# Decoder step with retention, gated recurrence, feed-forward and routed experts

A Trainium2 kernel in raw Bass, and a series of changes to it. Each change is traced through the code, then its result is given.

The kernel runs a retention layer, a dense feed-forward layer, a gated recurrent layer and a top-two mixture of eight experts over 256 prompt tokens and 8 sample tokens. The five engines run separate programs, ordered by counting semaphores: `bank_full` and `bank_free` pass each PSUM bank between the tensor engine and its readers before the expert part, and `piece_used` returns weight slots of `ring` to the loading queue. In the expert part each expert takes up to 96 tokens per round, and `rounds` is read at run time from `nri`. For every 512-column chunk the tensor engine computes gate and up products, the scalar engine applies `Silu`, the vector engine multiplies into `hide`, and the tensor engine accumulates the down product in banks 4 and 5. The result goes through `y_out` to `y_scr`, from which the pool engine gathers each token's two rows through `rowi`.

## The inputs

The reference program's inputs, by name, type and shape:

~~~text
x_prompt: float32 [1, 256, 1024]
x_sample: float32 [8, 1, 1024]
state_retention: float32 [1, 8, 4, 256, 512]
state_hgrn: float32 [1, 8, 8, 128, 128]
norm_mix_g: float32 [2, 1024]
norm_ffn_g: float32 [2, 1024]
final_norm_g: float32 [1024]
ret_w_in: float32 [1, 1024, 6144]
ret_gn_g: float32 [1, 2048]
ret_w_out: float32 [1, 2048, 1024]
hg_w_in: float32 [1, 1024, 4096]
hg_lb_param: float32 [2, 1024]
hg_norm_g: float32 [1, 1024]
hg_w_out: float32 [1, 1024, 1024]
ffn_w_gate: float32 [1, 1024, 2816]
ffn_w_up: float32 [1, 1024, 2816]
ffn_w_down: float32 [1, 2816, 1024]
moe_router: float32 [1, 1024, 8]
moe_w_gate: float32 [1, 8, 1024, 3584]
moe_w_up: float32 [1, 8, 1024, 3584]
moe_w_down: float32 [1, 8, 3584, 1024]
~~~

## The kernel

This version passes the check below. Parts that the changes do not touch are left out, as marked.

~~~python
from contextlib import ExitStack
import numpy as np
import concourse.bass as bass
from concourse import mybir
ALU = mybir.AluOpType
ACT = mybir.ActivationFunctionType
F32 = mybir.dt.float32
I32 = mybir.dt.int32
U32 = mybir.dt.uint32
AX = mybir.AxisListType
P = 128
D = 1024
KD = D // P
NP_ = 256
NS = 8
NT = NP_ + NS
PAST = 2048
RH, RDK, RDV = 4, 256, 512
HH = 8
FF = 2816
FT = FF // P
NE, FE = 8, 3584
C = 96
ROUNDS = -(-NT // C)
CHUNK = 64
NEPS, GEPS = 1e-6, 1e-5
PIECE = 4096
RING = 7
DRING = 5
EP = 3 * (FE // 512)
UNITS = 4
CONST = {}
# ... lines 33 to 38 left out
NCONST = _at
def constants():
    c = np.zeros((P, NCONST), np.float32)
    def put(name, v):
        a, b = CONST[name]
        c[:v.shape[0], a:b] = v.reshape(v.shape[0], -1)
# ... lines 45 to 85 left out
GAMMA = [float(np.float32(1.0 - 2.0 ** (-5 - h))) for h in range(RH)]
VEC = {"mix": 0, "ffn": 16, "gn": 32, "hgn": 48, "lb": 56}
NVEC = 72
# ... lines 89 to 97 left out
    def tile(kind, i):
        nonlocal n
        add(((kind, i), n % 4))
        n += 1
# ... lines 102 to 173 left out
def hybrid_step(nc, ins, outs):
    FILL, BANKS = fills()
    with ExitStack() as ctx:
        def sb(name, shape, dt=F32):
            return ctx.enter_context(nc.sbuf_tensor(name, shape, dt))
        def sem(name):
            return ctx.enter_context(nc.semaphore(name))
        ring = sb("ring", [P, RING * PIECE])
        AW = 14256
# ... lines 183 to 191 left out
        ps = ctx.enter_context(nc.psum_tensor("ps", [P, 8, 512], F32))
        def piece(s):
            return ring[:, s * PIECE:(s + 1) * PIECE]
        def cc(name):
            a, b = CONST[name]
            return cst[:, a:b]
# ... lines 198 to 206 left out
        def part(tensor, a, *shape):
            n = int(np.prod(shape))
            v = tensor[:, a:a + n]
            if len(shape) == 2:
                return v.rearrange("p (a b) -> p a b", a=shape[0])
            if len(shape) == 3:
                return v.rearrange("p (a b c) -> p a b c", a=shape[0], b=shape[1])
            return v
# ... lines 215 to 228 left out
        unit = part(ring, scratch, UNITS, 1536)
        s_out = part(ring, scratch + UNITS * 1536, 2, 1024)
        ksmp = part(small, 0, 8, 8)
        hid = part(arena, 0, FT, NT)
# ... lines 233 to 260 left out
        RB = 10784
# ... lines 262 to 271 left out
        r1 = part(arena, RB + 288, 3, 8)
        reff = part(arena, RB + 312, 3, ROUNDS * 8 + 8)
        wab = part(arena, RB + 440, 3, 4)
        va = part(arena, RB + 452, 2, 3)
        vt = part(arena, RB + 458, 2, 3)
        rowf = part(arena, RB + 464, 2, 3)
        rowi = arena[:, RB + 470:RB + 476].bitcast(U32).rearrange("p (a b) -> p a b", a=2)
        nrf = part(arena, RB + 476, 4)
        nri = arena[:, RB + 480:RB + 481].bitcast(I32)
        red3 = part(arena, RB + 484, 3)
        fsum = part(arena, RB + 488, 3)
        frs = part(arena, RB + 492, 3)
        ya = part(ring, 0, 3, D)
        yb = part(ring, 3072, 3, D)
        yf = part(ring, 6144, 3, D)
        ysq = part(ring, 9216, D)
        v_scr = nc.dram_tensor("v_scr", (NS, 2048), F32)
        i_scr = nc.dram_tensor("i_scr", (NS, D), F32)
        y_scr = nc.dram_tensor("y_scr", (ROUNDS * NE * C, D), F32)
        s_x = sem("tokens_loaded")
        s_c = sem("constants_loaded")
        s_v = sem("vectors_loaded")
        bank_full = [sem(f"bank_full{b}") for b in range(8)]
        bank_free = [sem(f"bank_free{b}") for b in range(8)]
        arrived = [sem(f"piece_arrived{s}") for s in range(DRING)]
        moe_arrived = [sem(f"expert_piece_arrived{s}") for s in range(RING)]
        piece_used = sem("piece_used")
        lb_in = sem("bound_shifted")
        lb_exp = sem("bound_exponentials")
        squares = sem("squares")
        h_ready = sem("h_ready")
        dve_step = sem("dve_step")
        act_step = sem("act_step")
        qk_ready = sem("qk_rotated")
        sq_summed = sem("squares_summed")
        pad_ok = sem("pad_rows_cleared")
        e_in = sem("softmax_shifted")
        fin_in = sem("combined")
        fin_mean = sem("final_mean")
        v_stored = sem("v_stored")
        s_store = [sem(f"ret_state_stored{j}") for j in range(2)]
        unit_s = [sem(f"unit_state_in{j}") for j in range(UNITS)]
        unit_v = [sem(f"unit_v_in{j}") for j in range(UNITS)]
        unit_new = sem("unit_updated")
        unit_pe = sem("unit_multiplied")
        unit_out = [sem(f"unit_stored{j}") for j in range(UNITS)]
        sq_ok = sem("o_squares")
        r8_ok = sem("row_rstd_ready")
        o_ok = sem("o_ready")
        f_ok = sem("forget_ready")
        logf_ok = sem("logf_ready")
        i_stored = sem("i_stored")
        lev_sub = sem("level_exponents")
        lev_exp = sem("level_exp")
        lev_x = sem("level_operands")
        hs_store = sem("hgrn_state_stored")
        hu_in = [sem(f"hunit_state_in{j}") for j in range(2)]
        hu_i = [sem(f"hunit_i_in{j}") for j in range(2)]
        hu_new = sem("hunit_updated")
        hu_pe = sem("hunit_multiplied")
        hu_out = [sem(f"hunit_stored{j}") for j in range(2)]
        rt_in = sem("router_loaded")
        e_ok = sem("softmax_exp")
        mask_ok = sem("choice_ready")
        route_ok = sem("routing_ready")
        sel_ok = sem("selection_ready")
        xg_full = sem("gathered")
        xe_ok = sem("expert_x_ready")
        gate_ok = sem("expert_silu_ready")
        hide_ok = sem("expert_hidden_ready")
        y_free = sem("expert_y_copied")
        y_store = sem("expert_y_stored")
        zero_ok = sem("zeros_ready")
        zero_stored = sem("zeros_stored")
        all_stored = sem("all_y_stored")
        ya_in = sem("rows_gathered")
        fin_sq = sem("final_squares")
        fin_std = sem("final_std")
        fin_ok = sem("final_ready")
        out_done = sem("outputs_stored")
        def bank(name, parts=P):
            return ps[0:parts, FILL[name][0], :]
        def filled(eng, name):
            b, k = FILL[name]
            eng.wait_ge(bank_full[b], k + 1)
        def frees(ins, name):
            ins.then_inc(bank_free[FILL[name][0]], 1)
        def freed(eng, name):
            b, k = FILL[name]
            eng.wait_ge(bank_free[b], k + 1)
        rwi = ins["ret_w_in"][0].rearrange("(k p) n -> p k n", p=P)
        rwo = ins["ret_w_out"][0].rearrange("(k p) n -> p k n", p=P)
        fwg = ins["ffn_w_gate"][0].rearrange("(k p) n -> p k n", p=P)
        fwu = ins["ffn_w_up"][0].rearrange("(k p) n -> p k n", p=P)
        fwd = ins["ffn_w_down"][0].rearrange("(k p) n -> p k n", p=P)
        hwi = ins["hg_w_in"][0].rearrange("(k p) n -> p k n", p=P)
        hwo = ins["hg_w_out"][0].rearrange("(k p) n -> p k n", p=P)
        dense = []
        for j in range(12):
# ... lines 371 to 379 left out
        HG_ORDER = (1, 0, 2, 3)
# ... lines 381 to 386 left out
        NDENSE = len(dense)
# ... lines 388 to 404 left out
        NCH = FE // 512
        epieces = []
        for c in range(NCH + 1):
            if c < NCH:
                epieces += [("g", c), ("u", c)]
            if c:
                epieces.append(("d", c - 1))
        assert len(epieces) == EP and EP % RING == 0
        epos = {name: t for t, name in enumerate(epieces)}
        def moe_source(e, kind, c):
            if kind == "d":
                return moe_d[:, bass.ds(e, 1), 4 * c:4 * c + 4, :]
            w = moe_g if kind == "g" else moe_u
            return w[:, bass.ds(e, 1), :, 512 * c:512 * c + 512]
        def moe_dest(kind, t):
            v = piece(t % RING)
            if kind == "d":
                return v.rearrange("p (e k n) -> p e k n", e=1, k=4)
            return v.rearrange("p (e k n) -> p e k n", e=1, k=8)
# ... lines 424 to 431 left out
        def _(sp):
# ... lines 433 to 447 left out
                    sp.wait_ge(piece_used, t - RING + 1)
                sp.dma_start(moe_dest(kind, t), moe_source(0, kind, c)).then_inc(moe_arrived[t % RING], 16)
            def expert(e, i):
                for t, (kind, c) in enumerate(epieces):
                    sp.wait_ge(piece_used, i * EP + (t - RING + 1))
                    sp.dma_start(moe_dest(kind, t), moe_source(e, kind, c)).then_inc(moe_arrived[t % RING], 16)
            with sp.Fori(1, NE) as e:
                expert(e, e)
            sp.wait_ge(route_ok, 1)
            rounds = sp.value_load(nri[0:1, 0:1], min_val=1, max_val=ROUNDS)
            with sp.If(rounds > 1):
                with sp.Fori(1, rounds) as r:
                    with sp.Fori(0, NE) as e:
                        expert(e, r * NE + e)
        @block.gpsimd
        def _(pool):
            def load_state(u):
                b, h = divmod(u, RH)
                if u >= UNITS:
                    pool.wait_ge(unit_pe, u - UNITS + 1)
                    pool.wait_ge(unit_out[h], 16 * b)
                pool.dma_start(unit[:, h, 0:1024].rearrange("p (k e) -> p k e", k=2), ret_in[b, h])\
                    .then_inc(unit_s[h], 16)
            for u in range(UNITS):
                load_state(u)
            nc.gpsimd.memset(s_out[:, 0, :], 0.0).then_inc(zero_ok, 1)
            pool.wait_ge(zero_ok, 1)
            nz = (ROUNDS - 1) * NE * C // P
            pool.dma_start(y_scr[NE * C:, :].rearrange("(t p) d -> p t d", p=P),
                           s_out[:, 0:1, :].to_broadcast([P, nz, D])).then_inc(zero_stored, 16)
            freed(pool, ("vtr", 14))
            freed(pool, ("vtr", 15))
            pool.dma_start(v_scr[:, :], v_smp).then_inc(v_stored, 16)
            pool.wait_ge(v_stored, 16)
            for u in range(NS * RH + 2):
                if u < NS * RH:
                    b, h = divmod(u, RH)
                    if u >= UNITS:
                        load_state(u)
                    pool.dma_start(unit[:, h, 1024:1536],
                                   v_scr[b, 512 * h:512 * h + 512].partition_broadcast(P))\
                        .then_inc(unit_v[h], 16)
                if u >= 2:
                    w = u - 2
                    b, h = divmod(w, RH)
                    pool.wait_ge(unit_new, w + 1)
                    pool.dma_start(ret_out[b, h], unit[:, h, 0:1024].rearrange("p (k e) -> p k e", k=2))\
                        .then_inc(unit_out[h], 16)
            filled(pool, ("so", 0))
            for h in range(UNITS):
                pool.wait_ge(unit_out[h], 16 * NS)
            def load_h(b):
                if b >= 2:
                    pool.wait_ge(hu_pe, b - 1)
                    pool.wait_ge(hu_out[b % 2], 16 * (b // 2))
                pool.dma_start(hunit[b % 2][:, 0, :].rearrange("p (h e) -> p h e", h=8), hg_in[b])\
                    .then_inc(hu_in[b % 2], 16)
            pool.wait_ge(s_store[0], 32)
            pool.wait_ge(s_store[1], 32)
            load_h(0)
            load_h(1)
            freed(pool, ("itr", 6))
            freed(pool, ("itr", 7))
            pool.dma_start(i_scr[:, :], i_smp).then_inc(i_stored, 16)
            pool.wait_ge(i_stored, 16)
            for b in range(NS + 1):
                if b < NS:
                    if b >= 2:
                        load_h(b)
                    pool.dma_start(hunit[b % 2][:, 1, :], i_scr[b, :].partition_broadcast(P)).then_inc(hu_i[b % 2], 16)
                if b:
                    w = b - 1
                    pool.wait_ge(hu_new, w + 1)
                    pool.dma_start(hg_out[w], hunit[w % 2][:, 0, :].rearrange("p (h e) -> p h e", h=8))\
                        .then_inc(hu_out[w % 2], 16)
            pool.wait_ge(all_stored, 1)
            for w, dst in enumerate((ya, yb)):
                for t in range(3):
                    m = P if t < 2 else NS
                    pool.indirect_dma_start(dst[0:m, t, :], None, y_scr[:, :],
                                            bass.IndirectOffsetOnAxis(ap=rowi[0:m, w, t:t + 1], axis=0))\
                        .then_inc(ya_in, 16)
        @block.scalar
        def _(act):
            A = nc.scalar
            steps = [0]
            def link(i):
                steps[0] += 1
                i.then_inc(act_step, 1)
                act.wait_ge(act_step, steps[0])
# ... lines 538 to 546 left out
            def norm(n):
                for hf_ in range(2):
                    if n:
                        freed(act, (("wo", "fd", "hw")[n - 1], 4 * hf_ + 3))
                        filled(act, (("wo", "fd", "hw")[n - 1], 7))
                    else:
                        for j in range(5):
                            freed(act, ("xt", j))
                    A.activation(hT[:, 4 * hf_:4 * hf_ + 4, :], xT[:, 4 * hf_:4 * hf_ + 4, :], ACT.Square)\
                        .then_inc(squares, 1)
                filled(act, ("ms", n))
                frees(A.activation(std[:, :], bank(("ms", n))[:, 0:NT], ACT.Sqrt, bias=eps_n), ("ms", n))
            act.wait_ge(s_c, 16)
            act.wait_ge(lb_in, 1)
            A.activation(lbt[:, 1:3, :], lbt[:, 1:3, :], ACT.Exp).then_inc(lb_exp, 1)
            norm(0)
            for i in range(16):
                filled(act, ("v", i))
                if i >= 2:
                    filled(act, ("vtr", i - 2))
                frees(A.copy(tmpT[:, i % 2, :], bank(("v", i))[:, 0:NT]), ("v", i))
            for h in range(RH):
                filled(act, ("kdt", h))
                if h >= 1:
                    filled(act, ("st", h - 1, 1))
                for st in range(2):
                    i = A.activation(kdec[:, st, :], bank(("kdt", h))[:, 256 * st:256 * st + 256], ACT.Copy,
                                     scale=dout[:, st, h:h + 1])
                frees(i, ("kdt", h))
                for j in range(2):
                    filled(act, ("o", h, j))
                    if h == 2 and j == 0:
                        act.wait_ge(v_stored, 16)
                    frees(A.copy(oT[:, 4 * h + 2 * j:4 * h + 2 * j + 2, 0:NP_],
                                 bank(("o", h, j)).rearrange("p (a t) -> p a t", a=2)), ("o", h, j))
                for j in range(2):
                    filled(act, ("st", h, j))
                    if h == 0 and j == 0:
                        act.wait_ge(zero_stored, 16)
                    if h >= 2 and j == 0:
                        act.wait_ge(s_store[h % 2], 16 * (h // 2))
                    i = A.copy(s_out[:, h % 2, 512 * j:512 * j + 512], bank(("st", h, j)))
                    frees(i, ("st", h, j))
                freed(act, ("st", h, 1))
                act.dma_start(ret_pout[h], s_out[:, h % 2, :].rearrange("p (k e) -> p k e", k=2))\
                    .then_inc(s_store[h % 2], 16)
            for i in range(16):
                filled(act, ("g", i))
                frees(A.activation(gT[:, i, :], bank(("g", i))[:, 0:NT], ACT.Silu), ("g", i))
            for h in range(RH):
                freed(act, ("mu", h))
                if h:
                    act.wait_ge(sq_summed, h)
                A.activation(sqg[:, :, :], oT[:, 4 * h:4 * h + 4, :], ACT.Square).then_inc(sq_ok, 1)
            filled(act, ("var", 0))
            frees(A.activation(std[0:8, :], bank(("var", 0), 8)[:, 0:NT], ACT.Sqrt, bias=eps_g[0:8]), ("var", 0))
            norm(1)
            for i in range(FT):
                filled(act, ("fg", i))
                if i >= 2:
                    freed(act, ("fu", i - 2))
                frees(A.activation(sg[:, i % 2, :], bank(("fg", i))[:, 0:NT], ACT.Silu), ("fg", i))
            norm(2)
            for h in range(HH):
# ... lines 611 to 640 left out
            freed(act, ("hs", 0))
            freed(act, ("hs", 1))
            act.dma_start(hg_pout, hs_out).then_inc(hs_store, 16)
            freed(act, ("hso", 0))
            for j in range(4):
                freed(act, ("ho", j))
            A.activation(hsq, oH[:, :, :], ACT.Square).then_inc(sq_ok, 1)
            filled(act, ("hvar", 0))
            frees(A.activation(std[0:8, :], bank(("hvar", 0), 8)[:, 0:NT], ACT.Sqrt, bias=eps_n[0:8]), ("hvar", 0))
            act.wait_ge(hs_store, 16)
            norm(3)
            act.dma_start(w_rt, ins["moe_router"][0].rearrange("(k p) e -> p k e", p=P)).then_inc(rt_in, 16)
            act.dma_start(gfin, ins["final_norm_g"].partition_broadcast(P)).then_inc(rt_in, 16)
            for j in range(12):
                filled(act, ("tok", j))
                src = bank(("tok", j))
                dst, t, q = (x_tok, j // 2, j % 2) if j < 6 else (h_tok, (j - 6) // 2, j % 2)
                m = P if t < 2 else NS
                if j >= 6 and t == 2:
                    act.wait_ge(pad_ok, 1)
                frees(A.copy(dst[0:m, t, 512 * q:512 * q + 512], src[0:m, :]), ("tok", j))
            act.wait_ge(e_in, 1)
            A.activation(prb, prb, ACT.Exp).then_inc(e_ok, 1)
            act.wait_ge(route_ok, 1)
            rounds = act.value_load(nri[0:1, 0:1], min_val=1, max_val=ROUNDS)
            act.sem_inc(y_free, 1)
            with act.Fori(0, rounds) as r:
                with act.Fori(0, NE) as e:
                    i = r * NE + e
                    for c in range(NCH):
                        act.wait_ge(piece_used, i * EP + (epos["g", c] + 1))
                        act.wait_ge(hide_ok, i * NCH + (1 + max(c - 1, 0)))
                        A.activation(act_g[:, c % 2, :], ps[:, c % 2, 0:4 * C], ACT.Silu).then_inc(gate_ok, 1)
                    act.wait_ge(piece_used, i * EP + EP)
                    A.copy(y_out[0:C, 0:512], ps[0:C, 4, :])
                    A.copy(y_out[0:C, 512:1024], ps[0:C, 5, :]).then_inc(y_free, 1)
                    act.wait_ge(y_free, i + 2)
                    act.dma_start(y_scr[bass.ds(i * C, C), :], y_out[0:C, :]).then_inc(y_store, 16)
                    act.wait_ge(y_store, i * 16 + 16)
            A.copy(frs[:, 0:1], red3[:, 0:1]).then_inc(all_stored, 1)
            for t in range(3):
                m = P if t < 2 else NS
                act.wait_ge(fin_in, t + 1)
                A.activation(ysq[0:m, :], yf[0:m, t, :], ACT.Square, accum_out=fsum[0:m, t:t + 1]).then_inc(fin_sq, 1)
                act.wait_ge(fin_mean, t + 1)
                A.activation(fsum[0:m, t:t + 1], fsum[0:m, t:t + 1], ACT.Sqrt).then_inc(fin_std, 1)
            for t in range(3):
                act.wait_ge(fin_ok, t + 1)
                if t < 2:
                    act.dma_start(outs["y_p"][0, P * t:P * t + P, :], yf[:, t, :]).then_inc(out_done, 16)
                else:
                    act.dma_start(outs["y_s"].rearrange("b s d -> (b s) d"), yf[0:NS, 2, :]).then_inc(out_done, 16)
            act.wait_ge(out_done, 48)
            for s_ in range(2):
                act.wait_ge(s_store[s_], 32)
                act.wait_ge(hu_out[s_], 16 * NS // 2)
            for s_ in range(UNITS):
                act.wait_ge(unit_out[s_], 16 * NS)
        @block.vector
        def _(dve):
            V = nc.vector
            steps = [0]
            def link(i):
                steps[0] += 1
                i.then_inc(dve_step, 1)
                dve.wait_ge(dve_step, steps[0])
# ... lines 707 to 717 left out
            a0, a1 = vec[:, VEC["lb"]:VEC["lb"] + 8], vec[:, VEC["lb"] + 8:VEC["lb"] + 16]
            link(V.tensor_tensor(lbt[:, 0, :], a0, a1, ALU.max))
            link(V.tensor_tensor(lbt[:, 1, :], a0, lbt[:, 0, :], ALU.subtract))
            V.tensor_tensor(lbt[:, 2, :], a1, lbt[:, 0, :], ALU.subtract).then_inc(lb_in, 1)
# ... lines 722 to 730 left out
            def norm(n, gain):
                freed(dve, ("ms", n))
                link(V.reciprocal(rstd[:, :], std[:, :]))
                filled(dve, ("ms", n))
                for k in range(KD):
                    V.scalar_tensor_tensor(out=hT[:, k, :], in0=xT[:, k, :], scalar=vec[:, gain + k:gain + k + 1],
                                           in1=rstd[:, :], op0=ALU.mult, op1=ALU.mult).then_inc(h_ready, 1)
            def residual(kind):
                for i in range(8):
                    filled(dve, (kind, i))
                    frees(V.tensor_tensor(xT[:, i, :], xT[:, i, :], bank((kind, i))[:, 0:NT], ALU.add), (kind, i))
                freed(dve, (kind, 7))
# ... lines 743 to 772 left out
            for u in range(NS * RH):
                b, h = divmod(u, RH)
                S = unit[:, h, 0:1024]
# ... lines 776 to 786 left out
            for h in range(RH):
                filled(dve, ("mu", h))
                o = oT[:, 4 * h:4 * h + 4, :]
                frees(V.tensor_tensor(o, o, bank(("mu", h))[:, 0:NT].unsqueeze(1).to_broadcast([P, 4, NT]),
                                      ALU.subtract), ("mu", h))
            freed(dve, ("var", 0))
# ... lines 793 to 825 left out
            T = [bch[:, :, c, CHUNK - 1] for c in range(4)]
# ... lines 827 to 829 left out
            def reader(l):
                return ("lv", l + 1, 3) if l <= 6 else ("cr", 1)
            def exponents(l):
                if l >= 2:
                    filled(dve, reader(l - 2))
                L = lev[l % 2]
                lc = L.rearrange("p (h c t) -> p h c t", h=8, t=CHUNK)
                tot = lambda a, b: bch[:, :, a:b, CHUNK - 1:CHUNK].to_broadcast([P, 8, b - a, CHUNK])
                if l <= 5:
                    m = 1 << l
                    n = 2048 // (2 * m)
                    bv = bcum.rearrange("p h t -> p (h t)").rearrange("p (n t) -> p n t", t=2 * m)
                    lv = L.rearrange("p (n t) -> p n t", t=2 * m)
                    mid = bv[:, :, m - 1:m].to_broadcast([P, n, m])
                    V.tensor_tensor(lv[:, :, m:], bv[:, :, m:], mid, ALU.subtract)
                    i = V.tensor_tensor(lv[:, :, 0:m], mid, bv[:, :, 0:m], ALU.subtract)
# ... lines 846 to 854 left out
                else:
                    link(V.tensor_tensor(lc, tot(0, 4), bch, ALU.subtract))
                    for c in range(3):
                        i = V.tensor_tensor(lc[:, :, c, :], lc[:, :, c, :],
                                            tots[:, c, :].unsqueeze(2).to_broadcast([P, 8, CHUNK]), ALU.add)
                i.then_inc(lev_sub, 1)
            def operands(l):
                dve.wait_ge(lev_exp, l + 1)
                L = lev[l % 2]
# ... lines 864 to 870 left out
                else:
                    L = L.rearrange("p (h t) -> p h t", h=8)
                    i = V.tensor_tensor(L, L, hk[:, :, 0:NP_], ALU.mult)
                i.then_inc(lev_x, 1)
            def choose(l):
                if l:
                    freed(dve, ("lv", l - 1, 3))
                for j in range(4):
                    filled(dve, ("lv", l, j))
                    src = bank(("lv", l, j)).rearrange("p (a t) -> p a t", a=4)
                    dst = att[:, 2 * j:2 * j + 2, :, :].rearrange("p h a t -> p (h a) t")
                    if l == 0:
                        i = V.tensor_tensor(dst, src, ident.unsqueeze(1).to_broadcast([P, 4, P]), ALU.mult)
                    else:
                        i = V.copy_predicated(dst, lvl[:, l - 1, :].unsqueeze(1).to_broadcast([P, 4, P]), src)
                    frees(i, ("lv", l, j))
            for h in range(UNITS):
# ... lines 888 to 908 left out
            for b in range(NS):
                S = hunit[b % 2][:, 0, :].rearrange("p (h e) -> p h e", h=8)
                I = hunit[b % 2][:, 1, :].rearrange("p (h e) -> p h e", h=8)
                dve.wait_ge(hu_in[b % 2], 16 * (b // 2 + 1))
                V.tensor_tensor(S, S, fsmp[:, :, b:b + 1].to_broadcast([P, 8, P]), ALU.mult)
                dve.wait_ge(hu_i[b % 2], 16 * (b // 2 + 1))
                link(V.tensor_tensor(I, I, hk[:, :, NP_ + b:NP_ + b + 1].to_broadcast([P, 8, P]), ALU.mult))
                V.tensor_tensor(S, S, I, ALU.add).then_inc(hu_new, 1)
            filled(dve, ("hso", 0))
# ... lines 918 to 938 left out
            link(V.reduce_max(red3, lg, AX.X))
            V.tensor_tensor(prb, lg, red3.unsqueeze(2).to_broadcast([P, 3, 8]), ALU.subtract).then_inc(e_in, 1)
            dve.wait_ge(e_ok, 1)
            link(V.reduce_sum(red3, prb, AX.X))
            link(V.reciprocal(fsum, red3))
            link(V.tensor_tensor(prb, prb, fsum.unsqueeze(2).to_broadcast([P, 3, 8]), ALU.mult))
            for t in range(3):
                link(V.max(m8[:, t, :], prb[:, t, :]))
                i = V.max_index(ix[:, t, :], m8[:, t, :], prb[:, t, :])
            link(i)
# ... lines 949 to 963 left out
            link(V.memset(reff, -1.0))
            for r in range(ROUNDS):
                link(V.tensor_scalar(r1, rk[:, 0:3, :], 1.0 - r * C, None, ALU.add))
                link(V.tensor_tensor(r1, r1, mm_, ALU.mult))
                link(V.tensor_scalar(reff[:, :, 8 * r:8 * r + 8], r1, -1.0, None, ALU.add))
            link(V.reduce_max(nrf[:, 0:1], rk[:, 3, :], AX.X))
            link(V.memset(nrf[:, 1:2], 1.0))
            for r in range(1, ROUNDS):
                link(V.tensor_scalar(nrf[:, 2:3], nrf[:, 0:1], float(r * C), None, ALU.is_gt))
                link(V.tensor_tensor(nrf[:, 1:2], nrf[:, 1:2], nrf[:, 2:3], ALU.add))
            link(V.tensor_copy(nri, nrf[:, 1:2]))
            for w, o in enumerate((oa, ob)):
                link(V.tensor_tensor(r1, rk[:, 0:3, :], o, ALU.mult))
                link(V.reduce_sum(va[:, w, :], r1, AX.X))
                link(V.tensor_scalar(rowf[:, w, :], ixf[:, :, w], float(C), None, ALU.mult))
                link(V.tensor_tensor(rowf[:, w, :], rowf[:, w, :], va[:, w, :], ALU.add))
                for r in range(1, ROUNDS):
                    link(V.tensor_scalar(vt[:, w, :], va[:, w, :], float(r * C), float((NE - 1) * C), ALU.is_ge,
                                         ALU.mult))
                    link(V.tensor_tensor(rowf[:, w, :], rowf[:, w, :], vt[:, w, :], ALU.add))
            V.tensor_copy(rowi, rowf).then_inc(route_ok, 1)
            def select(i):
                for t in range(3):
                    s = V.tensor_scalar(gsel[:, t, :], cc("slot"), reff[:, t, bass.ds(i, 1)], None, ALU.is_equal)
                s.then_inc(sel_ok, 1)
            dve.sem_inc(hide_ok, 1)
            select(0)
            dve.wait_ge(route_ok, 1)
            rounds = dve.value_load(nri[0:1, 0:1], min_val=1, max_val=ROUNDS)
            with dve.Fori(0, rounds) as r:
                with dve.Fori(0, NE) as e:
                    i = r * NE + e
                    dve.wait_ge(xg_full, i + 1)
                    for q in range(2):
                        V.tensor_copy(xe[:, 4 * q:4 * q + 4, :],
                                      ps[:, 6 + q, 0:4 * C].rearrange("p (a s) -> p a s", a=4)).then_inc(xe_ok, 1)
                    select(i + 1)
                    for c in range(NCH):
                        dve.wait_ge(piece_used, i * EP + (epos["u", c] + 1))
                        dve.wait_ge(gate_ok, i * NCH + (c + 1))
                        if c >= 2:
                            dve.wait_ge(piece_used, i * EP + (epos["d", c - 2] + 1))
                        V.tensor_tensor(hide[:, c % 2, :], act_g[:, c % 2, :], ps[:, 2 + c % 2, 0:4 * C], ALU.mult)\
                            .then_inc(hide_ok, 1)
            dve.wait_ge(ya_in, 96)
            for t in range(3):
                m = P if t < 2 else NS
                link(V.scalar_tensor_tensor(out=yf[0:m, t, :], in0=ya[0:m, t, :], scalar=wab[0:m, t, 0:1],
                                            in1=x_tok[0:m, t, :], op0=ALU.mult, op1=ALU.add))
                V.scalar_tensor_tensor(out=yf[0:m, t, :], in0=yb[0:m, t, :], scalar=wab[0:m, t, 1:2],
                                       in1=yf[0:m, t, :], op0=ALU.mult, op1=ALU.add).then_inc(fin_in, 1)
# ... lines 1015 to 1022 left out
        def _(pe):
            def claim(name):
                b, k = FILL[name]
                if k:
                    pe.wait_ge(bank_free[b], k)
            def close(ins, name):
                ins.then_inc(bank_full[FILL[name][0]], 1)
            def mm(out, lhsT, rhs, first=True, last=True):
                return nc.tensor.matmul(out, lhsT, rhs, start=first, stop=last)
# ... lines 1032 to 1045 left out
            def mean_square(n):
                claim(("ms", n))
                for k in range(KD):
                    if k % 4 == 0:
                        pe.wait_ge(squares, 2 * n + k // 4 + 1)
                    i = mm(bank(("ms", n))[:, 0:NT], cc("mean_d"), hT[:, k, :], k == 0, k == KD - 1)
                close(i, ("ms", n))
            def arrive(name):
                pe.wait_ge(arrived[where[name]], need[name])
            def project(name, w, n_norm=None):
                claim(name)
                for k in range(KD):
                    if n_norm is not None:
                        pe.wait_ge(h_ready, 8 * n_norm + k + 1)
                    i = mm(bank(name)[:, 0:NT], w[:, k, :], hT[:, k, :], k == 0, k == KD - 1)
                close(i, name)
            def pview(name, k, off=0, n=None):
                w = (n or PIECE // k) * k
                return piece(where[name])[:, off:off + w].rearrange("p (k n) -> p k n", k=k)
            def to_tokens(kind, src, dst):
                freed(pe, src)
                claim(dst)
                o = bank(dst)
                for a in range(2):
                    nc.tensor.transpose(o[:, P * a:P * a + P], kind[:, P * a:P * a + P], ident)
                close(nc.tensor.transpose(o[0:NS, 256:384], kind[:, NP_:NT], ident), dst)
# ... lines 1072 to 1118 left out
            def sample_unit(u):
                b, h = divmod(u, RH)
                pe.wait_ge(unit_new, u + 1)
                for e in range(4):
                    for k in range(2):
                        i = mm(bank(("so", 0))[:, NS * (4 * h + e) + b:NS * (4 * h + e) + b + 1],
                               unit[:, h, 512 * k + P * e:512 * k + P * e + P],
                               qT[:, 2 * h + k, NP_ + b:NP_ + b + 1], k == 0, k == 1)
                if u == NS * RH - 1:
                    close(i, ("so", 0))
                else:
                    i.then_inc(unit_pe, 1)
# ... lines 1131 to 1158 left out
            for j in range(4):
# ... lines 1160 to 1162 left out
                for a in range(2):
                    name = ("wo", 2 * j + a)
                    claim(name)
                    for k in range(16):
                        if name[1] == 0 and k % 4 == 0:
                            pe.wait_ge(o_ok, k // 4 + 1)
                        i = mm(bank(name)[:, 0:NT], w[:, k, P * a:P * a + P], oT[:, k, :], k == 0, k == 15)
# ... lines 1170 to 1194 left out
            for a, kind in enumerate(("hf", "hq", "hi", "hg")):
                for i in range(8):
# ... lines 1197 to 1199 left out
                    project((kind, i), pview(p_, 8)[:, :, P * (i % 4):P * (i % 4) + P], 2 if a + i == 0 else None)
                    if kind == "hi" and i:
                        to_tokens(itmp[:, (i - 1) % 2, :], ("hi", i - 1), ("itr", i - 1))
                if kind == "hi":
# ... lines 1204 to 1206 left out
            for l in range(8):
                if l:
                    pe.wait_ge(lev_x, l)
                for j in range(4):
                    name = ("lv", l, j)
                    claim(name)
                    for a in range(4):
                        h, t = 2 * j + a // 2, a % 2
                        if l:
                            L = lev[(l - 1) % 2].rearrange("p (h t) -> p h t", h=8)
# ... lines 1217 to 1222 left out
            L = lev[1].rearrange("p (h t) -> p h t", h=8)
# ... lines 1224 to 1230 left out
            L = lev[0].rearrange("p (n t) -> p n t", t=P)
# ... lines 1232 to 1300 left out
            claim(("lg", 0))
            for t in range(3):
                m = P if t < 2 else NS
                for k in range(KD):
                    i = mm(bank(("lg", 0))[0:m, 8 * t:8 * t + 8], hT[:, k, P * t:P * t + m], w_rt[:, k, :], k == 0, k == 7)
            close(i, ("lg", 0))
            pe.wait_ge(mask_ok, 1)
            claim(("rk", 0))
            for t in range(4):
                for s in range(min(t + 1, 3)):
                    i = mm(bank(("rk", 0))[:, 8 * t:8 * t + 8], cc("ltri") if s == t else ones, mm_[:, s, :],
                           s == 0, s == min(t, 2))
            close(i, ("rk", 0))
            for j in range(6, 12):
                freed(pe, ("tok", j))
            freed(pe, ("rk", 0))
            pe.wait_ge(route_ok, 1)
            rounds = pe.value_load(nri[0:1, 0:1], min_val=1, max_val=ROUNDS)
            with pe.Fori(0, rounds) as r:
                with pe.Fori(0, NE) as e:
                    n = r * NE + e
                    def expert_arrived(kind, c):
                        t = epos[kind, c]
                        pe.wait_ge(moe_arrived[t % RING], n * (16 * (EP // RING)) + 16 * (t // RING + 1))
                    def up(c):
                        pe.wait_ge(hide_ok, n * NCH + (1 + max(c - 1, 0)))
                        for z, kind in enumerate("gu"):
                            expert_arrived(kind, c)
                            w = piece(epos[kind, c] % RING).rearrange("p (k n) -> p k n", k=8)
                            for j in range(4):
                                for k in range(KD):
                                    i = mm(ps[:, 2 * z + c % 2, C * j:C * j + C], w[:, k, P * j:P * j + P],
                                           xe[:, k, :], k == 0, k == 7)
                            i.then_inc(piece_used, 1)
                    def down(c):
                        expert_arrived("d", c)
                        pe.wait_ge(hide_ok, n * NCH + (c + 2))
                        w = piece(epos["d", c] % RING).rearrange("p (k n) -> p k n", k=4)
                        if c == 0:
                            pe.wait_ge(y_free, n + 1)
                        for j in range(4):
                            for q in range(2):
                                i = mm(ps[0:C, 4 + q, :], hide[:, c % 2, C * j:C * j + C],
                                       w[:, j, 512 * q:512 * q + 512], c + j == 0, c + j == NCH + 2)
                        i.then_inc(piece_used, 1)
                    pe.wait_ge(sel_ok, n + 1)
                    for k in range(KD):
                        for t in range(3):
                            i = mm(ps[:, 6 + k // 4, C * (k % 4):C * (k % 4) + C], h_tok[:, t, P * k:P * k + P],
                                   gsel[:, t, :], t == 0, t == 2)
                    i.then_inc(xg_full, 1)
                    pe.wait_ge(xe_ok, n * 2 + 2)
                    for c in range(NCH + 1):
                        if c < NCH:
                            up(c)
                        if c:
                            down(c - 1)
INPUTS = ["x_prompt", "x_sample", "state_retention", "state_hgrn", "norm_mix_g", "norm_ffn_g", "final_norm_g",
          "ret_w_in", "ret_gn_g", "ret_w_out", "hg_w_in", "hg_lb_param", "hg_norm_g", "hg_w_out", "ffn_w_gate",
          "ffn_w_up", "ffn_w_down", "moe_router", "moe_w_gate", "moe_w_up", "moe_w_down"]
OUTPUTS = [("y_p", (1, NP_, D)), ("y_s", (NS, 1, D)), ("ret_p", (1, 1, RH, RDK, RDV)),
           ("ret_s", (1, NS, RH, RDK, RDV)), ("hg_p", (1, 1, HH, P, P)), ("hg_s", (1, NS, HH, P, P))]
def kernel(**inputs):
    import concourse.bacc as bacc
    from concourse.bass_utils import run_bass_kernel_spmd
    nc = bacc.Bacc("TRN2", target_bir_lowering=False, num_devices=1)
    arrays = {name: np.ascontiguousarray(inputs[name]) for name in INPUTS}
    arrays["consts"] = constants()
    ins = {n: nc.dram_tensor("in_" + n, a.shape, mybir.dt.from_np(a.dtype), kind="ExternalInput").ap()
           for n, a in arrays.items()}
    outs = {n: nc.dram_tensor("out_" + n, s, F32, kind="ExternalOutput").ap() for n, s in OUTPUTS}
    hybrid_step(nc, ins, outs)
    r = run_bass_kernel_spmd(nc, [{"in_" + n: a for n, a in arrays.items()}], core_ids=[0])
    return tuple(r.results[0]["out_" + n] for n, _ in OUTPUTS)
~~~

## The check

Each version is built for the chip and then run in the instruction-level simulator with its race detector on. The run must end, and the outputs must be finite and agree with the reference within bounds. A version can fail by a data race (a PSUM bank conflict among them), a semaphore race, a deadlock, NaN or inf, wrong values, a read of memory that it has not written, or a refusal by the build. The simulator fills memory that was never written with NaN and refuses most reads of bytes that still belong to an earlier tile.

## Change 1, to the kernel above

~~~diff
--- before.py
+++ after.py
@@ -318,6 +318,7 @@
         sq_ok = sem("o_squares")
         r8_ok = sem("row_rstd_ready")
         o_ok = sem("o_ready")
+        hid_ok = sem("hidden_ready")
         f_ok = sem("forget_ready")
         logf_ok = sem("logf_ready")
         i_stored = sem("i_stored")
@@ -341,8 +342,6 @@
         hide_ok = sem("expert_hidden_ready")
         y_free = sem("expert_y_copied")
         y_store = sem("expert_y_stored")
-        zero_ok = sem("zeros_ready")
-        zero_stored = sem("zeros_stored")
         all_stored = sem("all_y_stored")
         ya_in = sem("rows_gathered")
         fin_sq = sem("final_squares")
@@ -470,11 +469,6 @@
                     .then_inc(unit_s[h], 16)
             for u in range(UNITS):
                 load_state(u)
-            nc.gpsimd.memset(s_out[:, 0, :], 0.0).then_inc(zero_ok, 1)
-            pool.wait_ge(zero_ok, 1)
-            nz = (ROUNDS - 1) * NE * C // P
-            pool.dma_start(y_scr[NE * C:, :].rearrange("(t p) d -> p t d", p=P),
-                           s_out[:, 0:1, :].to_broadcast([P, nz, D])).then_inc(zero_stored, 16)
             freed(pool, ("vtr", 14))
             freed(pool, ("vtr", 15))
             pool.dma_start(v_scr[:, :], v_smp).then_inc(v_stored, 16)
@@ -581,8 +575,6 @@
                                  bank(("o", h, j)).rearrange("p (a t) -> p a t", a=2)), ("o", h, j))
                 for j in range(2):
                     filled(act, ("st", h, j))
-                    if h == 0 and j == 0:
-                        act.wait_ge(zero_stored, 16)
                     if h >= 2 and j == 0:
                         act.wait_ge(s_store[h % 2], 16 * (h // 2))
                     i = A.copy(s_out[:, h % 2, 512 * j:512 * j + 512], bank(("st", h, j)))
@@ -663,20 +655,20 @@
             A.activation(prb, prb, ACT.Exp).then_inc(e_ok, 1)
             act.wait_ge(route_ok, 1)
             rounds = act.value_load(nri[0:1, 0:1], min_val=1, max_val=ROUNDS)
-            act.sem_inc(y_free, 1)
             with act.Fori(0, rounds) as r:
                 with act.Fori(0, NE) as e:
                     i = r * NE + e
                     for c in range(NCH):
                         act.wait_ge(piece_used, i * EP + (epos["g", c] + 1))
-                        act.wait_ge(hide_ok, i * NCH + (1 + max(c - 1, 0)))
+                        act.wait_ge(hide_ok, i * NCH + max(c - 1, 0))
                         A.activation(act_g[:, c % 2, :], ps[:, c % 2, 0:4 * C], ACT.Silu).then_inc(gate_ok, 1)
                     act.wait_ge(piece_used, i * EP + EP)
+                    act.wait_ge(y_store, i * 16)
                     A.copy(y_out[0:C, 0:512], ps[0:C, 4, :])
                     A.copy(y_out[0:C, 512:1024], ps[0:C, 5, :]).then_inc(y_free, 1)
-                    act.wait_ge(y_free, i + 2)
+                    act.wait_ge(y_free, i + 1)
                     act.dma_start(y_scr[bass.ds(i * C, C), :], y_out[0:C, :]).then_inc(y_store, 16)
-                    act.wait_ge(y_store, i * 16 + 16)
+            act.wait_ge(y_store, rounds * (16 * NE))
             A.copy(frs[:, 0:1], red3[:, 0:1]).then_inc(all_stored, 1)
             for t in range(3):
                 m = P if t < 2 else NS
@@ -986,7 +978,6 @@
                 for t in range(3):
                     s = V.tensor_scalar(gsel[:, t, :], cc("slot"), reff[:, t, bass.ds(i, 1)], None, ALU.is_equal)
                 s.then_inc(sel_ok, 1)
-            dve.sem_inc(hide_ok, 1)
             select(0)
             dve.wait_ge(route_ok, 1)
             rounds = dve.value_load(nri[0:1, 0:1], min_val=1, max_val=ROUNDS)
@@ -1323,7 +1314,7 @@
                         t = epos[kind, c]
                         pe.wait_ge(moe_arrived[t % RING], n * (16 * (EP // RING)) + 16 * (t // RING + 1))
                     def up(c):
-                        pe.wait_ge(hide_ok, n * NCH + (1 + max(c - 1, 0)))
+                        pe.wait_ge(hide_ok, n * NCH + max(c - 1, 0))
                         for z, kind in enumerate("gu"):
                             expert_arrived(kind, c)
                             w = piece(epos[kind, c] % RING).rearrange("p (k n) -> p k n", k=8)
@@ -1334,10 +1325,10 @@
                             i.then_inc(piece_used, 1)
                     def down(c):
                         expert_arrived("d", c)
-                        pe.wait_ge(hide_ok, n * NCH + (c + 2))
+                        pe.wait_ge(hide_ok, n * NCH + (c + 1))
                         w = piece(epos["d", c] % RING).rearrange("p (k n) -> p k n", k=4)
                         if c == 0:
-                            pe.wait_ge(y_free, n + 1)
+                            pe.wait_ge(y_free, n)
                         for j in range(4):
                             for q in range(2):
                                 i = mm(ps[0:C, 4 + q, :], hide[:, c % 2, C * j:C * j + C],
~~~

The change drops the zero fill of `y_scr` and its semaphores, drops the starting increments of `hide_ok` and `y_free` with waits lowered by one, moves the `y_store` wait, and declares `hid_ok`. Two things are to be checked: whether every `y_scr` row the gathers through `rowi` read has been stored, and whether the new `hide_ok`, `y_free` and `y_store` thresholds order every buffer reuse.

`rowf` is `ixf[:, :, w]` times 96 plus `va`, the token's place in its expert's queue, and each r of 1 and 2 with `va` at least 96r adds 672. With r = va // 96 that is row 96 * (8r + e) + (va - 96r). The loop stores rows 96i to 96i + 95 for i = 8r + e. Slice 3 of `rk` is the expert's count. A place of 96r or more makes it exceed 96r, so `nrf[:, 1:2]` includes round r. Every gathered row is stored, and `act.wait_ge(y_store, rounds * (16 * NE))` precedes the increment of `all_stored`.

Each expert adds 7 to `hide_ok`. `n * NCH + max(c - 1, 0)` covers multiply c - 2, which follows `Silu` c - 2 through `gate_ok`, so `act_g` and both banks of that parity are free. For c below 2 it covers the previous expert's seven. `n * NCH + (c + 1)` covers multiply c, which writes what `down(c)` reads.

`y_free` at n means that banks 4 and 5 were copied n times. `y_store` at 16i covers all i stores issued so far, so `y_out` may be overwritten.

Verdict: it passes the check.

Result: the version passed the check.

## Change 2, on top of change 1

~~~diff
--- before.py
+++ after.py
@@ -315,10 +315,10 @@
         unit_new = sem("unit_updated")
         unit_pe = sem("unit_multiplied")
         unit_out = [sem(f"unit_stored{j}") for j in range(UNITS)]
+        centred = sem("o_centred")
         sq_ok = sem("o_squares")
         r8_ok = sem("row_rstd_ready")
         o_ok = sem("o_ready")
-        hid_ok = sem("hidden_ready")
         f_ok = sem("forget_ready")
         logf_ok = sem("logf_ready")
         i_stored = sem("i_stored")
@@ -342,6 +342,8 @@
         hide_ok = sem("expert_hidden_ready")
         y_free = sem("expert_y_copied")
         y_store = sem("expert_y_stored")
+        zero_ok = sem("zeros_ready")
+        zero_stored = sem("zeros_stored")
         all_stored = sem("all_y_stored")
         ya_in = sem("rows_gathered")
         fin_sq = sem("final_squares")
@@ -469,6 +471,11 @@
                     .then_inc(unit_s[h], 16)
             for u in range(UNITS):
                 load_state(u)
+            nc.gpsimd.memset(s_out[:, 0, :], 0.0).then_inc(zero_ok, 1)
+            pool.wait_ge(zero_ok, 1)
+            nz = (ROUNDS - 1) * NE * C // P
+            pool.dma_start(y_scr[NE * C:, :].rearrange("(t p) d -> p t d", p=P),
+                           s_out[:, 0:1, :].to_broadcast([P, nz, D])).then_inc(zero_stored, 16)
             freed(pool, ("vtr", 14))
             freed(pool, ("vtr", 15))
             pool.dma_start(v_scr[:, :], v_smp).then_inc(v_stored, 16)
@@ -575,6 +582,8 @@
                                  bank(("o", h, j)).rearrange("p (a t) -> p a t", a=2)), ("o", h, j))
                 for j in range(2):
                     filled(act, ("st", h, j))
+                    if h == 0 and j == 0:
+                        act.wait_ge(zero_stored, 16)
                     if h >= 2 and j == 0:
                         act.wait_ge(s_store[h % 2], 16 * (h // 2))
                     i = A.copy(s_out[:, h % 2, 512 * j:512 * j + 512], bank(("st", h, j)))
~~~

The change restores the zero fill of the later rows of `y_scr` with `zero_ok` and `zero_stored`, and declares `centred` in place of `hid_ok`. Two things are to be checked: whether the `zero_stored` wait orders the fill's read of `s_out` and its write of `y_scr` before later writes to either, and whether the declarations of `centred` and `hid_ok` match what the engine programs use.

The pool engine issues four loads without a wait, clears `s_out[:, 0, :]`, waits for `zero_ok` and issues the fill. With `nz` = 2 * 8 * 96 / 128 = 12 it writes rows 768 to 2303 of `y_scr`. Nothing ahead of it depends on the scalar engine, so `zero_stored` reaches 16. The Trainium skill's DMA page states that the full 16 means all data has landed, so the read of `s_out` is over too.

The scalar engine waits for that 16 before its copy for h = 0, j = 0, its first write of `s_out`. Its stores to `y_scr` are issued later in the same program, so rows from 768 up are rewritten only after the fill. The gathers stand behind `all_stored`, which the scalar engine raises later still.

The kernel above binds neither `centred` nor `hid_ok` and builds, so no untouched line names them, and for `centred` this diff adds only a declaration. The subtraction of `("mu", h)` signals through `frees`, and the scalar engine waits with `freed(act, ("mu", h))`. `zero_ok` and `zero_stored` are declared and used. The 99 semaphores fit in the 256 on the core, of which some are reserved.

Verdict: it passes the check.

Result: the version passed the check.

## Change 3, to the kernel above

~~~diff
--- before.py
+++ after.py
@@ -986,7 +986,6 @@
                 for t in range(3):
                     s = V.tensor_scalar(gsel[:, t, :], cc("slot"), reff[:, t, bass.ds(i, 1)], None, ALU.is_equal)
                 s.then_inc(sel_ok, 1)
-            dve.sem_inc(hide_ok, 1)
             select(0)
             dve.wait_ge(route_ok, 1)
             rounds = dve.value_load(nri[0:1, 0:1], min_val=1, max_val=ROUNDS)
~~~

The change removes the vector engine's single increment of `hide_ok` ahead of `select(0)` and leaves every wait on `hide_ok` as it was. Two things are to be checked: whether the first expert's waits on `hide_ok` in `up(0)` and before the first `Silu` can be met, and whether the wait of `n * NCH + (c + 2)` in `down` matches the increments made by the `hide` multiplies.

`up(c)` begins with `pe.wait_ge(hide_ok, n * NCH + (1 + max(c - 1, 0)))`, which asks for 1 at n = 0, c = 0. The increments left are on the vector engine's multiplies into `hide`. Multiply 0 stands behind a wait for `epos["u", c] + 1` on `piece_used`. `epieces` puts gate chunk 0 at 0 and up chunk 0 at 1, so that wait asks for 2. Both of those increments come from matmuls that `up(0)` issues after its own wait. The first `Silu` asks `piece_used` for 1 before it tests `hide_ok`.

In `down(c)`, `n * NCH + (c + 2)` is one above the c + 1 multiplies it needs. At n = 0, c = 6 it asks for 8 where the expert makes 7, a second fault. `up(0)` comes earlier in the tensor engine's program, so it is met first.

`sel_ok`, `xg_full` and `xe_ok` are all reached. Then the tensor engine holds at `hide_ok` 0 of 1, the vector engine at `piece_used` 0 of 2, and the scalar engine at 0 of 1. Each waits on a later instruction of another, and none can move.

Verdict: it deadlocks.

Result: the version deadlocked.

~~~text
DeadlockException: Deadlock detected!
simulate(): machine quiescent with 5 timeline(s) still parked — deadlock:
  Core 0: DVE waits for PE, PE waits for DVE.
  The program has branches, so an instruction said to be still to come may never run.
  Core 0: DVE is stuck at I-5864 (FusedRegOps, just before kernel.py:1005): piece_used (Sem131) is 0 and must be >= 2. PE I-5278 (Matmult, kernel.py:1030) would add 1, but comes 32 instructions after I-5869, where PE is stuck; 20 more instructions would add to it.
  Core 0: PE is stuck at I-5869 (FusedRegOps, just before kernel.py:1030): expert_hidden_ready (Sem187) is 0 and must be >= 1. DVE I-2365 (TensorTensor, kernel.py:1005) would add 1, but comes 1 instruction after I-5864, where DVE is stuck; 6 more instructions would add to it.
[cut]
~~~

## Change 4, to the kernel above

~~~diff
--- before.py
+++ after.py
@@ -663,7 +663,6 @@
             A.activation(prb, prb, ACT.Exp).then_inc(e_ok, 1)
             act.wait_ge(route_ok, 1)
             rounds = act.value_load(nri[0:1, 0:1], min_val=1, max_val=ROUNDS)
-            act.sem_inc(y_free, 1)
             with act.Fori(0, rounds) as r:
                 with act.Fori(0, NE) as e:
                     i = r * NE + e
~~~

The change removes the scalar engine's single increment of `y_free` ahead of the expert loop and leaves every wait on `y_free` as it was. Two things are to be checked: whether the scalar engine's wait for `i + 2` after the copies into `y_out` can be met, and whether the tensor engine's wait for `n + 1` in `down(0)` can be met at the first expert.

The increment of `y_free` that remains is on the scalar engine's second copy into `y_out`, one for each expert. After the copies of expert i the count is i + 1, and `act.wait_ge(y_free, i + 2)` then holds the engine that alone could raise it. That wait can never be met. It lies behind `act.wait_ge(piece_used, i * EP + EP)`, which asks for 21 at the first expert.

The tensor engine runs `up(0)`, `up(1)`, then `down(0)`. The two `up` calls raise `piece_used` to 4. In `down(0)` the wait for `hide_ok` of 2 is met by the vector engine's starting increment and multiply 0. Then `pe.wait_ge(y_free, n + 1)` asks for 1 while the count is 0.

The scalar engine finishes `Silu` for chunks 0 and 1. For chunk 2 it waits for `epos["g", c] + 1`, which is 6, because down chunk 0 holds position 4 and gate chunk 2 position 5. Increments 5 and 6 come from `down(0)` and `up(2)`, both behind the tensor engine's wait. That wait needs the scalar engine's copies, which come after chunk 6. The circle closes in the first expert, before the scalar engine's own unmeetable wait.

Verdict: it deadlocks.

Result: the version deadlocked.

~~~text
DeadlockException: Deadlock detected!
simulate(): machine quiescent with 37 timeline(s) still parked — deadlock:
  Core 0: ACT waits for PE, PE waits for ACT.
  The program has branches, so an instruction said to be still to come may never run.
  Core 0: ACT is stuck at I-1234 (RegisterAlu, just before kernel.py:672): piece_used (Sem131) is 4 and must be >= 6. PE I-5278 (Matmult, kernel.py:1030) adds 1 on each pass of its loop, and PE is stuck in that loop at I-5384; 20 more instructions would add to it.
  Core 0: PE is stuck at
~~~
